# A change to a kernel

A Trainium2 kernel in raw Bass. Each change is traced through the code before it is run; then its result is given, and at the end why.

## The inputs

From the reference program:

~~~python
D_MODEL = 1024
BATCH = 1
SEQ = 512
DEPTH = 2
CHUNK = 64
N_MIXERS = 2
POOL_WINDOWS = (2, 4, 8, 16)
N_POOL_GROUPS = len(POOL_WINDOWS)
POOL_GROUP_DIM = D_MODEL // N_POOL_GROUPS
CONV_WIDTH = 3
D_FF = ((8 * D_MODEL // 3 + 255) // 256) * 256
N_SUB = 3
N_MOD = 3
RMS_EPS = 1e-6
N_POOL_LAYERS = (DEPTH + 1) // 2
N_CONV_LAYERS = DEPTH // 2
DEPTH_2 = 1
D_MIX = D_MODEL
SB_HEADS = 8
SB_HEAD_DIM = 64
D_SB = SB_HEADS * SB_HEAD_DIM
D_RG = D_MIX - D_SB
RG_BLOCKS = 8
RG_BLOCK_DIM = D_RG // RG_BLOCKS
CONV_WIDTH_2 = 4
RG_C = 8.0
D_IN_PROJ = 3 * D_SB + 2 * D_RG
Q_BLOCK = 128
PEER_HEADS = 8
PEER_N_KEYS = 128
PEER_N_EXPERTS = PEER_N_KEYS * PEER_N_KEYS
PEER_D_KEY = 256
PEER_HALF = PEER_D_KEY // 2
PEER_TOPK = 16
TOKEN_CHUNK = 128
EPS = 1e-6
_drawn_inputs = setup_inputs
def setup_inputs(seed=0):
    out = dict(first_inputs(seed))
    for name, value in second_inputs(seed + 1).items():
        if name != "x":
            out[name + "_2"] = value
    return out
def setup_inputs(seed=0):
    import zlib
    import numpy as np
    out = dict(_drawn_inputs(seed))
    spreads = {}
    factors = {'q_norm_2': 5.19,
     'k_norm_2': 5.398,
     'rg_b_a_2': 32.041,
     'rg_b_x_2': 8.0,
     'out_norm_sb_2': 9.241,
     'out_norm_rg_2': 9.088,
     'norm_ffn_2': 9.897}
    for name, (base, spread) in spreads.items():
        noise = np.random.default_rng([zlib.crc32(name.encode()), seed]).standard_normal(out[name].shape)
        drawn = base * np.exp(spread * noise) if base else spread * noise
        out[name] = __import__('jax').numpy.asarray(drawn.astype(out[name].dtype))
    for name, factor in factors.items():
        out[name] = (out[name] * factor).astype(out[name].dtype)
    return out
~~~

## The kernel

This version passes the check below. Parts that the changes do not touch are left out, as marked.

~~~python
import concourse.bass as bass
from concourse import mybir
import numpy as np
F32 = mybir.dt.float32
F32R = mybir.dt.float32r
BF16 = mybir.dt.bfloat16
U32 = mybir.dt.uint32
ALU = mybir.AluOpType
ACT = mybir.ActivationFunctionType
AXX = mybir.AxisListType.X
P = 128
T = 512
D = 1024
KT = D // P
FF = 2816
FT = FF // P
GB = 8
R = 4
LOOK = 3
SEG = {}
# ... lines 21 to 28 left out
    SEG[_name] = (_at, _n)
# ... lines 30 to 36 left out
N_GROUPS = _at
# ... lines 38 to 47 left out
                  ("b_a", 4), ("b_x", 4), ("lam", 4), ("out_gain", KT), ("norm_ffn", KT),
                  ("zero2", KT), ("eps2", 1)):
    SMALL2[_name] = _at
    _at += _n
N_SMALL2 = _at
HEADS = 8
# ... lines 54 to 60 stand in the diff
PH = 8
HP = 2 * PH
# ... lines 63 to 77 stand in the diff
def tiles_before(norms, n):
# ... lines 79 to 85 stand in the diff
    base = (nc.sbuf_base + 63) // 64 * 64
    raw = place("raw", 0, [P, R, GB, P], F32)
    whi = place("whi", 16, [P, R, GB, P], F32R)
    wlo = place("wlo", 32, [P, R, GB, P], F32R)
    x = place("x", 48, [P, KT, T], F32)
    hhi = place("hhi", 64, [P, KT, T], F32R)
# ... lines 92 to 152 left out
    sq_plain = place("sq_plain", 203.25, [P, N_PLAIN, P], F32)
# ... lines 154 to 163 left out
    cand = place("cand", 122, [P, PH, TOP * TOP], F32)
    rest2 = place("rest2", 130, [P, PH, TOP * TOP], F32)
    is_pos = place("is_pos", 138, [P, PH, TOP, TOP], BF16)
    prod = place("prod", 142, [P, PH, TOP, TOP], BF16)
    best_v = place("best_v", 190, [P, PH, TOP], F32)
    best_p = place("best_p", 190.5, [P, PH, TOP], U32)
    pos_u = place("pos_u", 191, [P, 2, PH, TOP], U32)
    pos_b = place("pos_b", 192, [P, 2, PH, TOP], BF16)
# ... lines 172 to 191 stand in the diff
    def sem(name):
        if name not in sems:
            sems[name] = nc.alloc_semaphore(name)
        return sems[name]
    const_landed = sem("const_landed")
    raw_landed = [sem(f"raw_landed{s}") for s in range(R)]
    hi_ready = sem("hi_ready")
    lo_ready = sem("lo_ready")
# ... lines 200 to 276 left out
    keys_ready = sem("keys_ready")
    qthi_ready = sem("qthi_ready")
    qt_ready = sem("qt_ready")
    scores_done = sem("scores_done")
    top_step = sem("top_step")
# ... lines 282 to 298 stand in the diff
    gelu_done = sem("gelu_done")
    we_mul = sem("we_mul")
    we_hi_ready = sem("we_hi_ready")
    we_ready = sem("we_ready")
    y_added = sem("y_added")
    def S(name, k=0, n=1):
        return small[:, SMALL[name] + k:SMALL[name] + k + n]
    def S2(name, k=0, n=1):
        return small2[:, SMALL2[name] + k:SMALL2[name] + k + n]
    def shift_of(n, k):
        return mod[:, 3 * n * KT + k:3 * n * KT + k + 1] if n < 6 else S2("zero2", k)
    def scale_of(n, k):
# ... lines 311 to 319 stand in the diff
    LATE = 7
    assert FT == BODY * BODIES + 2 and ADA_AT[0] + BODIES == LATE and ADA_AT[1] + BODIES == ADA_AT[2] and ADA_AT[2] + BODIES == 18
    SUB_NORM = {0: 0, 1: 2, 2: 3, 3: 5}
    n_groups = N_GROUPS
    with nc.Block() as block:
        @block.sync
        def _(sp):
            sp.dma_start(small[:, :], smalls).then_inc(const_landed, 16)
            sp.dma_start(mean_d[:, :], consts[:, 0:P]).then_inc(const_landed, 16)
            sp.dma_start(corr[:, :], consts[:, P:P + 32]).then_inc(const_landed, 16)
            sp.dma_start(x[:, :, :], xin).then_inc(const_landed, 16)
            def load(c, i, m):
                s = c % R
                if c >= R:
                    sp.wait_ge(lo_ready, at(c - R + 1, i, m))
                sp.dma_start(raw[:, s, :, :], stream[at(c, i, m)] if i is None else stream[bass.ds(i * m + c, 1)].rearrange("a p g n -> (a p) g n")).then_inc(raw_landed[s], 16)
# ... lines 336 to 347 left out
        def _(pool):
            def lo(c, i, m):
                s = c % R
                pool.wait_ge(hi_ready, at(c + 1, i, m))
                pool.tensor_tensor(wlo[:, s, :, :], raw[:, s, :, :], whi[:, s, :, :].bitcast(F32),
                                   ALU.subtract).then_inc(lo_ready, 1)
            def lo_range(first, last):
                n = (last - first) // R
                with pool.Fori(0, n) as i:
                    for j in range(first, first + R):
# ... lines 358 to 389 stand in the diff
                if c >= n_groups:
                    return
                s = c % R
                act.wait_ge(raw_landed[s], at(16 * (c // R + 1), i, 16 * m // R))
                if c >= R:
                    act.wait_ge(pe_groups, at(c - R + 1, i, m))
                act.activation(whi[:, s, :, :], raw[:, s, :, :], ACT.Copy).then_inc(hi_ready, 1)
# ... lines 397 to 415 left out
            def norm(n, h_out, src=x, t0=0, squared=0):
# ... lines 417 to 419 left out
                act.activation(std[:, :], psum[7][:, :], ACT.Sqrt, bias=S("eps") if n < 7 else S2("eps2")).then_inc(std_ready, 1)
                if h_out is not None:
                    for k in range(NORM_TILES[n]):
                        act.wait_ge(xn_ready, tiles_before(SCALED_NORMS, n) + k + 1)
                        h_out(n, k)
# ... lines 425 to 430 stand in the diff
                def tile(j, i, units=False):
                    g = g0 + 2 * j
                    t = FT * q + j
                    hi(g + LOOK, i, 2 * BODY)
                    hi(g + LOOK + 1, i, 2 * BODY)
                    act.wait_ge(pe_groups, at(g + 1, i, 2 * BODY))
                    if t >= 2:
                        act.wait_ge(u_mul, at(t - 1, i, BODY))
                    act.activation(silu[:, j % 2, :], psum[2 * (j % 2)][:, :], ACT.Silu).then_inc(silu_ready, 1)
                    act.wait_ge(u_mul, at(t + 1, i, BODY))
                    act.activation(uhi[:, j, :] if i is None else uhi[:, bass.ds(i * BODY + j, 1), :].rearrange("p a t -> p (a t)"), u32[:, j % 2, :], ACT.Copy).then_inc(uhi_ready, 1)
# ... lines 442 to 447 stand in the diff
                    for j in range(BODY, 2 * BODY):
                        tile(j, i, it0 is not None)
                for j in range(BODY * BODIES, FT):
                    tile(j, None)
                g1 = SEG[f"ffn{q}_out"][0]
                for half in range(2):
                    c = g1 + half * (FT // 2) + LOOK
# ... lines 455 to 465 left out
            for k in range(KT):
                act.dma_start(first_raw[:, k, :], ada[k, :, 0:4 * T]).then_inc(first_landed[k], 16)
# ... lines 468 to 481 left out
            def pool_round(k):
                act.wait_ge(pool_mixed, k + 1)
                act.activation(hhi[:, k, :], mix32[:, k % 2, :], ACT.Copy).then_inc(pool_hi, 1)
# ... lines 485 to 494 left out
            def conv_tile(j, i):
# ... lines 496 to 500 left out
                act.activation(cgate[:, j % 2, :], psum[3 * (j % 2)][:, :], ACT.Copy).then_inc(cgate_ready, 1)
# ... lines 502 to 504 left out
                act.activation(yhi[:, j, :], y32[:, j % 2, :], ACT.Copy).then_inc(yhi_ready, 1)
# ... lines 506 to 514 left out
            act.dma_start(small2[:, :], smalls2).then_inc(const2_landed, 16)
            act.dma_start(sq_plain[:, :, :], consts2[:, 0:N_PLAIN, :]).then_inc(const2_landed, 16)
            act.dma_start(round_raw[:, :], consts2[:, N_PLAIN:, :].rearrange("p a n -> p (a n)")).then_inc(const2_landed, 16)
# ... lines 518 to 543 left out
            def q_round(t):
                act.wait_ge(qn_ready, t + 1)
                dst = q_hi if t < CT else k_hi
# ... lines 547 to 591 left out
            for c in range(CT):
                act.activation(v_hi[:, c, :], psum[c][:, :], ACT.Copy).then_inc(vhi_ready, 1)
# ... lines 594 to 618 left out
            act.dma_start(key32[:, :, :], keys).then_inc(keys_landed, 16)
# ... lines 620 to 622 left out
            act.activation(key_hi[:, :, :], key32[:, :, :], ACT.Copy).then_inc(keys_hi, 1)
# ... lines 624 to 630 left out
            for t in range(HP):
# ... lines 632 to 635 left out
                act.activation(qt_hi[:, t % 2, :], psum[t % 2][:, :], ACT.Copy).then_inc(qthi_ready, 1)
            up = SEG["up"][0]
            def store_acts(m, i):
                act.wait_ge(gelu_done, at(m + 1, i, 4))
                dst = expert_acts[m] if i is None else expert_acts[bass.ds(i * 4 + m, 1)].rearrange("a n t -> (a n) t")
                act.dma_start(dst, act_out[:, m % 4, :]).then_inc(acts_stored[m % 4], 16)
            def column(m, i):
                hi(up + m + LOOK, i, 4)
                act.wait_ge(pe_groups, at(up + m + 1, i, 4))
                if m >= 4:
                    act.wait_ge(acts_stored[m % 4], at(16 * (m // 4), i, 16))
                act.activation(act_out[:, m % 4, :], psum[4 + m % 4][:, :], ACT.Gelu_apprx_tanh).then_inc(gelu_done, 1)
                if m:
                    store_acts(m - 1, i)
            def columns_run(m0, n):
                if m0 == 0:
                    for m in range(4):
                        column(m, None)
                    m0, n = 4, n - 4
# ... lines 655 to 696 stand in the diff
                    m = MB * b + j
                    if b:
                        hi(v_group(b - 1, j) + LOOK, i, 2 * MB)
                    if b < NB:
                        if m + 3 < NK:
                            load_column(m + 3, i)
                        act.wait_ge(we_mul, at(m + 1, i, 2 * MB))
# ... lines 704 to 720 stand in the diff
            with act.Fori(0, NB // 2 - 2) as i:
                out_step(2, i)
                out_step(3, i)
            for b in range(NB - 2, NB + 1):
                out_step(b, None)
        @block.vector
        def _(dve):
            def ada_units(c, n, i=None, m=0):
                acc = ada_accs[c // 8 % 2]
                for u in range(c, c + n):
# ... lines 731 to 734 left out
                    if k:
                        dve.wait_ge(ada_used, at(u, i, m))
                        dve.scalar_tensor_tensor(acc[:, :], ada_raw[:, u % 4, :], cond[:, k:k + 1], acc[:, :],
                                                 ALU.mult, ALU.add).then_inc(ada_used, 1)
# ... lines 739 to 741 left out
            def ada_finish(it, i=None, m=0):
                dve.wait_ge(ada_summed, at(it + 1, i, m))
                cols = mod[:, it * KT:(it + 1) * KT] if i is None else mod[:, bass.ds(i * KT + it * KT, KT)]
                bias = S("ada_b", it * KT, KT) if i is None else small[:, bass.ds(i * KT + (SMALL["ada_b"] + it * KT), KT)]
                dve.tensor_tensor(cols, psum[6][:, 0:KT], bias, ALU.add).then_inc(mod_ready, 1)
            def scales(n):
                dve.wait_ge(mod_ready, 3 * n + 2)
                dve.scalar_tensor_tensor(coef[:, 0, n * KT:(n + 1) * KT], mod[:, (3 * n + 1) * KT:(3 * n + 2) * KT], 1.0,
                                         S("norm_g", n * KT, KT), ALU.add, ALU.mult).then_inc(coef_ready, 1)
                dve.wait_ge(coef_ready, n + 1)
            def gates(n, factor):
                dve.wait_ge(mod_ready, 3 * n + 3)
                dst, gate = coef[:, 1, n * KT:(n + 1) * KT], mod[:, (3 * n + 2) * KT:(3 * n + 3) * KT]
                if isinstance(factor, float):
                    dve.tensor_scalar(dst, gate, factor, None, ALU.mult).then_inc(gate_ready, 1)
                else:
                    dve.tensor_tensor(dst, gate, factor, ALU.mult).then_inc(gate_ready, 1)
                dve.wait_ge(gate_ready, n + 1)
            def add_square(n, k):
                s0 = tiles_before(ALL_NORMS, n)
                dve.wait_ge(sq_ready, s0 + k + 1)
                if k:
                    dve.wait_ge(sq_used, s0 + k)
                    dve.tensor_tensor(sqsum[:, :], sqsum[:, :], sq[:, k % 2, :], ALU.add).then_inc(sq_used, 1)
# ... lines 766 to 771 left out
            def norm_rest(n, src=x, t0=0):
# ... lines 773 to 776 left out
                for k in range(NORM_TILES[n]):
                    dve.wait_ge(hhi_ready, tiles_before(SPLIT_NORMS, n) + k + 1)
                    dve.scalar_tensor_tensor(hlo[:, k + o_k, :], h32[:, k + o_k, :], shift_of(n, k), hhi[:, k + o_k, :].bitcast(F32),
                                             ALU.add, ALU.subtract).then_inc(h_ready, 1)
            def ffn(q):
# ... lines 782 to 784 left out
                def tile(j, i):
                    g = g0 + 2 * j
                    t = FT * q + j
                    dve.wait_ge(silu_ready, at(t + 1, i, BODY))
                    dve.wait_ge(pe_groups, at(g + 2, i, 2 * BODY))
                    if t >= 2:
                        dve.wait_ge(uhi_ready, at(t - 1, i, BODY))
                    dve.tensor_tensor(u32[:, j % 2, :], silu[:, j % 2, :], psum[2 * (j % 2) + 1][:, :],
                                      ALU.mult).then_inc(u_mul, 1)
                    dve.wait_ge(uhi_ready, at(t + 1, i, BODY))
                    if i is None:
                        a, b = uhi[:, j, :], ulo[:, j, :]
                    else:
                        a, b = (z[:, bass.ds(i * BODY + j, 1), :].rearrange("p a t -> p (a t)") for z in (uhi, ulo))
                    dve.tensor_tensor(b, u32[:, j % 2, :], a.bitcast(F32), ALU.subtract).then_inc(u_ready, 1)
# ... lines 800 to 861 left out
            def pool_mix(k):
# ... lines 863 to 868 left out
                while sft < w:
                    lo = 2 * sft - 1
                    dst = bufs[b]
# ... lines 872 to 1039 left out
            def take_o(h):
                dve.wait_ge(pv_done, CT * (h + 1))
                rows = slice(64 * (h % 2), 64 * (h % 2) + 64)
                dve.tensor_copy(o[rows, h // 2, :], psum[4 + h % 2][rows, :]).then_inc(o_ready, 1)
            for u, (h, i) in enumerate(UNITS):
                n = T - P * i
                buf, cols = sp[:, u % 2, 0:n], slice(ATT_OFF[i], ATT_OFF[i] + n)
# ... lines 1047 to 1049 left out
                dve.scalar_tensor_tensor(buf, psum[u % 4][:, 0:n], 0.0, buf, ALU.max, ALU.add).then_inc(sp_ready, 1)
                dve.wait_ge(sp_ready, 2 * u + 1)
                dve.tensor_tensor(sp[:, u % 2, 0:P], sp[:, u % 2, 0:P], sq_plain[:, MASK, :], ALU.mult).then_inc(sp_ready, 1)
# ... lines 1053 to 1055 left out
                dve.tensor_copy(l_hi[:, h % 2, cols], buf).then_inc(lhi_ready, 1)
                dve.wait_ge(lhi_ready, u + 1)
                dve.tensor_tensor(l_lo[:, h % 2, cols], buf, l_hi[:, h % 2, cols].bitcast(F32), ALU.subtract).then_inc(l_ready, 1)
# ... lines 1059 to 1066 left out
            dve.tensor_tensor(key_lo[:, :, :], key32[:, :, :], key_hi[:, :, :].bitcast(F32), ALU.subtract).then_inc(keys_ready, 1)
            g0 = SEG["mix_out"][0]
            for k in range(KT):
                dve.wait_ge(pe_groups, g0 + k + 1)
                dve.tensor_tensor(x[:, k, :], psum[k][:, :], x[:, k, :], ALU.add).then_inc(x_ready, 1)
# ... lines 1072 to 1075 left out
            dve.tensor_copy(iota_b[:, :], sq_plain[:, IOTA, :]).then_inc(iota_ready, 1)
# ... lines 1077 to 1079 left out
            def top(ins):
                tops[0] += 1
                ins.then_inc(top_step, 1)
            def best_keys(t):
                h, half = t // 2, t % 2
# ... lines 1085 to 1100 left out
            for t in range(HP + 1):
                if t < HP:
                    dve.wait_ge(qthi_ready, t + 1)
                    dve.tensor_tensor(qt_lo[:, t % 2, :], psum[t % 2][:, :], qt_hi[:, t % 2, :].bitcast(F32), ALU.subtract).then_inc(qt_ready, 1)
# ... lines 1105 to 1107 left out
            tops_done()
            steps = [0]
            def sel(ins):
                steps[0] += 1
                ins.then_inc(sel_step, 1)
            def seld():
# ... lines 1114 to 1139 stand in the diff
                seld()
                sel(dve.tensor_copy(pos_b[:, :, :, :], pos_u[:, :, :, :]))
                seld()
                for half in range(2):
                    sel(dve.tensor_tensor(is_pos[:, :, :, :], iota_b[:, 0:TOP].unsqueeze(1).unsqueeze(1).to_broadcast(grid),
                                          pos_b[:, half, :, :].unsqueeze(3).to_broadcast(grid), ALU.is_equal))
                    seld()
# ... lines 1147 to 1154 stand in the diff
                sel(dve.tensor_reduce(esum[:, 0, :], expo[:, :, :], AXX, ALU.add))
# ... lines 1156 to 1200 stand in the diff
                        if m >= 2:
                            dve.wait_ge(we_ready, at(m - 1, i, 2 * MB))
                        dve.tensor_tensor(we32[:, m % 2, :], act_in[:, m % 4, :], g_ring[:, m % 4, :], ALU.mult).then_inc(we_mul, 1)
                        dve.wait_ge(we_hi_ready, at(m + 1, i, 2 * MB))
                        if b >= 2 and j == 0:
                            dve.wait_ge(pe_groups, at(v_group(b - 2, KT - 1) + 1, i, 2 * MB))
                        dve.tensor_tensor(we[:, b % 2, 1, j, :], we32[:, m % 2, :], we[:, b % 2, 0, j, :].bitcast(F32),
                                          ALU.subtract).then_inc(we_ready, 1)
                    if b:
                        dve.wait_ge(pe_groups, at(v_group(b - 1, j) + 1, i, 2 * MB))
# ... lines 1211 to 1217 stand in the diff
                out_step(3, i)
            out_step(NB, None)
        @block.tensor
        def _(pe):
            def three(bank, s, b, rhi, rlo, start, stop, last=None):
                pe.matmul(bank, whi[:, s, b, :], rhi, start=start, stop=False)
                pe.matmul(bank, whi[:, s, b, :], rlo, start=False, stop=False)
                return pe.matmul(bank, wlo[:, s, b, :], rhi, start=False, stop=stop)
            def row_group(bank, c, i=None, m=0, hi=None, lo=None, first=None, ready=h_ready):
                hi = hhi if hi is None else hi
                lo = hlo if lo is None else lo
                pe.wait_ge(lo_ready, at(c + 1, i, m))
                for k in range(GB):
                    if first is not None:
                        pe.wait_ge(ready, first + k + 1)
                    mm = three(bank, c % R, k, hi[:, k, :], lo[:, k, :], k == 0, k == GB - 1)
                mm.then_inc(pe_groups, 1)
            def first_pair(banks, c, first):
                pe.wait_ge(lo_ready, c + 2)
                for k in range(GB):
                    pe.wait_ge(hhi_ready, first + k + 1)
# ... lines 1239 to 1242 left out
                for k in range(GB):
                    pe.wait_ge(h_ready, first + k + 1)
                    for g in range(2):
                        mm = pe.matmul(banks[g][:, :], whi[:, (c + g) % R, k, :], hlo[:, k, :], start=False, stop=k == GB - 1)
                        if k == GB - 1:
                            mm.then_inc(pe_groups, 1)
            def ada_sums(it, i=None, m=0):
# ... lines 1250 to 1252 left out
                for c in range(KT):
                    acc = ada_accs[c // 4]
                    mm = pe.matmul(psum[6][:, c:c + 1], acc[:, (c % 4) * P:(c % 4 + 1) * P], one_col[:, :], start=True, stop=True)
                mm.then_inc(ada_summed, 1)
# ... lines 1257 to 1260 left out
            def ffn(q, h_first):
                g0 = SEG[f"ffn{q}_in"][0]
                it0 = ADA_AT.get(q)
                def tile(j, i):
                    t = FT * q + j
                    if j >= 2:
                        pe.wait_ge(u_mul, at(t - 1, i, BODY))
                    row_group(psum[2 * (j % 2)][:, :], g0 + 2 * j, i, 2 * BODY)
                    row_group(psum[2 * (j % 2) + 1][:, :], g0 + 2 * j + 1, i, 2 * BODY)
# ... lines 1270 to 1281 left out
                if it0 is not None:
                    pe.wait_ge(mod_ready, it0 + BODIES)
                g1 = SEG[f"ffn{q}_out"][0]
                def out_group(half, f, i):
# ... lines 1286 to 1288 left out
                    last = i is None and f == FT // 2 - 1
# ... lines 1290 to 1293 left out
                    for d in range(4):
                        for a in range(2):
                            mm = three(psum[4 - 4 * half + d][:, :], c % R, a * 4 + d, *tiles[a],
# ... lines 1297 to 1313 left out
            for c in range(2 * KT):
                mm = pe.matmul(psum[6][:, c:c + 1], first_acc[:, c * P:(c + 1) * P], one_col[:, :], start=True, stop=True)
# ... lines 1316 to 1319 left out
            for g in range(4):
# ... lines 1321 to 1324 left out
                for o in range(2):
                    for k in range(2):
                        mm = three(psum[2 * g + o][:, :], c % R, (g % 2) * 4 + o * 2 + k, hhi[:, 2 * g + k, :], hlo[:, 2 * g + k, :],
# ... lines 1328 to 1368 left out
            c0 = SEG["gates"][0]
            pe.wait_ge(lo_ready, c0 + 1)
            for c in range(CT):
# ... lines 1372 to 1376 left out
                for part in range(2):
                    mm = three(psum[2 * (c % 2) + part][:, :], c0 % R, 2 * c + part, xc_hi[:, c, :], xc_lo[:, c, :], True, True)
# ... lines 1379 to 1385 left out
            for c in range(CT):
                s = (g0 + c) % R
                pe.wait_ge(lo_ready, g0 + c + 1)
                for a in range(2):
                    k = 2 * c + a
                    rh, rl = (w[:, s, 4 * a:4 * a + 4, :].rearrange("p b n -> p (b n)") for w in (whi, wlo))
                    for st in range(CT):
                        cols = slice(st * P, st * P + P)
                        pe.matmul(psum[st][:, :], hhi[:, k, cols], rh, start=k == 0, stop=False)
                        pe.matmul(psum[st][:, :], hlo[:, k, cols], rh, start=False, stop=False)
                        mm = pe.matmul(psum[st][:, :], hhi[:, k, cols], rl, start=False, stop=k == KT - 1)
# ... lines 1397 to 1449 left out
            def keyed_scores(t):
                pe.wait_ge(qt_ready, t + 1)
                if t >= 2:
                    pe.wait_ge(top_step, 5 * TT * (t - 1))
                for tt in range(TT):
                    cols = slice(tt * P, (tt + 1) * P)
# ... lines 1456 to 1458 left out
                    mm = pe.matmul(out, qt_lo[:, t % 2, cols], key_hi[:, t, :], start=False, stop=True)
                mm.then_inc(scores_done, 1)
# ... lines 1461 to 1469 left out
            up = SEG["up"][0]
            def column(m, i):
                if m >= 4:
                    pe.wait_ge(gelu_done, at(m - 3, i, 4))
                row_group(psum[4 + m % 4][:, :], up + m, i, 4)
            def columns_run(m0, n):
                if m0 == 0:
                    for m in range(4):
                        column(m, None)
                    m0, n = 4, n - 4
# ... lines 1480 to 1517 stand in the diff
                    if b:
# ... lines 1519 to 1525 stand in the diff
            with pe.Fori(0, NB // 2 - 1) as i:
                down(2, i)
                down(3, i)
def columns(v):
    return np.ascontiguousarray(np.asarray(v).reshape(-1, P).T)
def rows_as_groups(w):
    w = np.asarray(w)
    n = w.shape[1] // P
    return w.reshape(KT, P, n, P).transpose(2, 1, 0, 3)
def layout(x, c, ada_w, ada_b, norm_g, ffn_w_in, ffn_w_out, pool_w, pool_scale, conv_w_in, conv_w, conv_w_out, final_g,
           norm_mix_2, w_in_2, q_norm_2, k_norm_2, conv_w_2, conv_b_2, rg_w_a_2, rg_b_a_2, rg_w_x_2, rg_b_x_2, rg_lambda_2,
           out_norm_sb_2, out_norm_rg_2, w_out_2, norm_ffn_2, peer_w_query_2, peer_sub_keys_2, peer_u_2, peer_v_2):
    A = np.asarray
# ... lines 1539 to 1558 left out
        for part, w in enumerate((rg_w_a_2, rg_w_x_2)):
# ... lines 1560 to 1571 left out
    sub_keys = np.ascontiguousarray(A(peer_sub_keys_2)[0].reshape(HP, NK, P).transpose(2, 0, 1))
    stream = np.concatenate(parts)
    ada = A(ada_w).reshape(2 * KT, P, 9 * D)
    smalls = np.concatenate([columns(A(c)), columns(A(ada_b)), columns(A(norm_g)), columns(A(pool_scale)), columns(A(conv_w)),
                             columns(A(final_g)), np.zeros((P, KT), np.float32), np.full((P, 1), 1e-6, np.float32)], 1)
    corr = np.concatenate([w / np.arange(1, w) for w in (2, 4, 8, 16)] + [np.zeros(6)])
    consts = np.concatenate([np.full((P, P), 1 / D), np.tile(corr, (P, 1))], 1).astype(np.float32)
    xin = np.ascontiguousarray(A(x)[0].T.reshape(KT, P, T).transpose(1, 0, 2))
    twice = lambda g: np.tile(A(g).reshape(64, 1), (2, 1))
    smalls2 = np.concatenate([columns(A(norm_mix_2)), twice(q_norm_2), twice(k_norm_2), columns(A(conv_w_2)), columns(A(conv_b_2)),
                              columns(A(rg_b_a_2)), columns(A(rg_b_x_2)), columns(A(rg_lambda_2)),
                              columns(A(out_norm_sb_2)), columns(A(out_norm_rg_2)), columns(A(norm_ffn_2)),
# ... lines 1584 to 1593 stand in the diff
    nc = bacc.Bacc("TRN2", target_bir_lowering=False, num_devices=1)
    arrays, args = {}, []
    for name, a in layout(**inputs).items():
        arrays[name + "_dram"] = a
        args.append(nc.dram_tensor(name + "_dram", a.shape, mybir.dt.from_np(a.dtype), kind="ExternalInput").ap())
    args.append(nc.dram_tensor("out_dram", (P, KT, T), F32, kind="ExternalOutput").ap())
    build(nc, *args)
# ... lines 1601 to 1603 left out
~~~

## The check

Each version is built for the chip and then run in the instruction-level simulator with its race detector on. The run must end, and the outputs must be finite and agree with the reference within bounds. A version can fail by a data race, a semaphore race, a deadlock, NaN or inf, wrong values, a read of memory that it has not written, or a refusal by the build. The simulator fills memory that was never written with NaN and refuses most reads of bytes that still belong to an earlier tile.

## Change 1, to the kernel above

~~~diff
--- before.py
+++ after.py
@@ -54,7 +54,7 @@
 QK_BANK = (4, 5, 2, 3)
 CT = 4
 N_PLAIN = 5
-BLK, MASK, MEAN_H, IDENT, IOTA = range(N_PLAIN)
+BLK, MASK, MEAN_H, TOKEN, IOTA = range(N_PLAIN)
 TRI, ONES, IDENT_R, FAR = range(4)
 ATT_OFF = [0, 512, 896, 1152]
 ATT_COLS = 1280
@@ -63,15 +63,11 @@
 NK = 128
 TOP = 16
 TT = T // P
-TC = 8
 MB = 8
 NB = NK // MB
 LEAD = 8
-CHUNKS = P // TC
-GAP = 8
-assert TT * (LEAD + CHUNKS + GAP) == NK and LEAD % 4 == GAP % 4 == CHUNKS % 4 == 0
+ZERO_M = 6
 LOWEST = -3.0e38
-EARLY = NK // 2
 UNITS = [(h, i) for h in range(HEADS) for i in reversed(range(CT))]
 def at(c, i, m):
     return c if i is None else i * m + c
@@ -79,7 +75,7 @@
     return sum(NORM_TILES[m] for m in norms if m < n)
 def v_group(b, d):
     return SEG["down"][0] + MB * b + d
-def build(nc, stream, ada, smalls, consts, smalls2, consts2, keys, xin, out):
+def build(nc, stream, ada, smalls, consts, smalls2, consts2, keys, zeros, xin, out):
     KB = 1024
     def place(name, kib, shape, dt):
         return nc.alloc_sbuf_tensor_at(name, shape, dt, offset=base + int(kib * KB))
@@ -172,20 +168,18 @@
     below = place("below", 192.5, [P, PH, TOP], F32)
     expo = place("expo", 193, [P, PH, TOP], F32)
     esum = place("esum", 193.5, [P, 2, PH], F32)
-    chosen = place("chosen", 194, [P, 3, PH * TOP], F32)
-    left = place("left", 195.5, [P, 2, P], F32)
+    chosen = place("chosen", 194, [P, 2, PH * TOP], F32)
+    row_t = place("row_t", 195.5, [P, PH * TOP], F32)
     iota_b = place("iota_b", 202, [P, P], BF16)
-    hot_n = place("hot_n", 177, [P, 2, TC, P], BF16)
-    hot_m = place("hot_m", 181, [P, 2, TC, P], BF16)
-    hot_w = place("hot_w", 185, [P, 2, 3, TC, P], BF16)
-    pick = place("pick", 197, [P, 5, T], BF16)
-    spread = place("spread", 100, [P, NK, P], F32)
-    g_ring = place("g_ring", 172, [P, 4, T], F32)
+    cell = place("cell", 197, [P, TT, PH * TOP], U32)
+    pay = place("pay", 199, [P, TT, PH * TOP], F32)
+    g_ring = place("g_ring", 184, [P, 4, T], F32)
     act_out = place("act_out", 164, [P, 4, T], F32)
-    act_in = place("act_in", 185, [P, 4, T], F32)
-    we32 = place("we32", 181, [P, 2, T], F32)
+    act_in = place("act_in", 172, [P, 4, T], F32)
+    we32 = place("we32", 180, [P, 2, T], F32)
     we = place("we", 100, [P, 2, 2, MB, T], F32R)
-    expert_weights = nc.dram_tensor("expert_weights", (TT, P, NK, P), F32).ap()
+    expert_weights = nc.dram_tensor("expert_weights", (NK, P, T), F32).ap()
+    weight_cells = expert_weights.rearrange("m n (t a) -> (m n t) a", a=1)
     expert_acts = nc.dram_tensor("expert_acts", (NK, P, T), F32).ap()
     psum = [nc.alloc_psum_tensor(f"bank{b}", [P, T], F32) for b in range(8)]
     sems = {}
@@ -282,17 +276,10 @@
     sel_step = sem("sel_step")
     below_ready = sem("below_ready")
     exp_ready = sem("exp_ready")
-    chosen_ready = sem("chosen_ready")
-    turned = sem("turned")
-    pick_step = sem("pick_step")
+    gain_ready = sem("gain_ready")
+    zeroed = sem("zeroed")
+    scattered = sem("scattered")
     iota_ready = sem("iota_ready")
-    hot_mark = sem("hot_mark")
-    hot_ready = sem("hot_ready")
-    hot_third = sem("hot_third")
-    hot_used = sem("hot_used")
-    spread_ready = sem("spread_ready")
-    spilled = sem("spilled")
-    spilled_late = sem("spilled_late")
     acts_stored = [sem(f"acts_stored{s}") for s in range(4)]
     a_landed = [sem(f"a_landed{s}") for s in range(4)]
     g_landed = [sem(f"g_landed{s}") for s in range(4)]
@@ -311,9 +298,6 @@
         if n < 6:
             return coef[:, 0, n * KT + k:n * KT + k + 1]
         return S2("norm_mix", k) if n == 7 else S2("norm_ffn", k) if n == 10 else S2("out_gain", k + (4 if n == 9 else 0))
-    def hot_column(part, c, i):
-        cols = pick[:, part, TC * c:TC * c + TC] if i is None else pick[:, part, bass.ds(i * (4 * TC) + TC * c, TC)]
-        return cols.unsqueeze(2).to_broadcast([P, TC, P])
     BODY = 4
     BODIES = FT // BODY
     ADA_AT = {0: 2, 1: 8, 2: 13}
@@ -358,32 +342,16 @@
                         lo(j, i, R)
                 for c in range(first + n * R, last):
                     lo(c, None, 0)
-            up = SEG["up"][0]
-            lo_range(0, up + LOOK)
-            def third_rows(c, i):
-                pool.wait_ge(hot_mark, at(c + 1, i, 4))
-                if c >= 2:
-                    pool.wait_ge(hot_used, at(c - 1, i, 4))
-                pool.tensor_tensor(hot_w[:, c % 2, 2, :, :], hot_m[:, c % 2, :, :], hot_column(4, c, i), ALU.mult).then_inc(hot_third, 1)
-            def columns_run(m0, n):
-                with pool.Fori(0, n // 4) as i:
-                    for m in range(m0, m0 + 4):
-                        lo(up + m + LOOK, i, 4)
-            columns_run(0, TT * LEAD)
+            lo_range(0, SEG["up"][0] + LOOK)
+            pool.wait_ge(zeroed, 16 * FT)
             for tt in range(TT):
-                m0 = TT * LEAD + tt * (CHUNKS + GAP)
-                c0 = tt * CHUNKS
-                if tt == 0:
-                    for k in range(4):
-                        third_rows(c0 + k, None)
-                        lo(up + m0 + k + LOOK, None, 0)
-                    m0, c0 = m0 + 4, c0 + 4
-                with pool.Fori(0, CHUNKS // 4 - (tt == 0)) as i:
-                    for k in range(4):
-                        third_rows(c0 + k, i)
-                        lo(up + m0 + k + LOOK, i, 4)
-                columns_run(TT * LEAD + tt * (CHUNKS + GAP) + CHUNKS, GAP)
-            lo_range(up + NK + LOOK, n_groups)
+                pool.wait_ge(gain_ready, tt + 1)
+                for h in range(PH):
+                    for r in range(TOP):
+                        e = h * TOP + r
+                        pool.indirect_dma_start(weight_cells, bass.IndirectOffsetOnAxis(ap=cell[:, tt, e:e + 1], axis=0),
+                                                pay[:, tt, e:e + 1], None, compute_op=ALU.add).then_inc(scattered, 16)
+                    pool.wait_ge(scattered, 16 * TOP * (PH * tt + h + 1))
         @block.scalar
         def _(act):
             def hi(c, i=None, m=0):
@@ -425,6 +393,13 @@
             def h_high(n, k):
                 o_k = k + (4 if n == 9 else 0)
                 act.activation(hhi[:, o_k, :], h32[:, o_k, :], ACT.Identity, bias=shift_of(n, k)).then_inc(hhi_ready, 1)
+            def zero_fill(j, i):
+                m0 = ZERO_M * j
+                n = ZERO_M if j < BODY * BODIES else (NK - ZERO_M * BODY * BODIES) // 2
+                if j >= BODY * BODIES:
+                    m0 = ZERO_M * BODY * BODIES + n * (j - BODY * BODIES)
+                dst = expert_weights[m0:m0 + n] if i is None else expert_weights[bass.ds(i * (ZERO_M * BODY) + m0, n)]
+                act.dma_start(dst.rearrange("m n t -> n m t"), zeros[0:n].rearrange("m n t -> n m t")).then_inc(zeroed, 16)
             def ffn(q):
                 g0 = SEG[f"ffn{q}_in"][0]
                 it0 = ADA_AT.get(q)
@@ -442,6 +417,8 @@
                     if units:
                         for k in range(4):
                             ada_load(16 * it0 + 4 * j + k, i, 16)
+                    if q == 3:
+                        zero_fill(j, i)
                 for j in range(BODY):
                     tile(j, None, it0 is not None)
                 with act.Fori(0, BODIES - 1) as i:
@@ -655,42 +632,20 @@
                 with act.Fori(0, n // 4) as i:
                     for m in range(m0, m0 + 4):
                         column(m, i)
-            def take_rows(c, i, cols):
-                act.wait_ge(hot_used, at(c + 1, i, 4))
-                for half in range(2):
-                    k = cols + 4 * half
-                    dst = spread[:, :, bass.ds(i * (4 * TC) + k, 4)]
-                    act.activation(dst.rearrange("p m t -> p t m"), psum[2 * (c % 2) + half][:, :].rearrange("p (t m) -> p t m", t=4), ACT.Copy).then_inc(spread_ready, 1)
             for tt in range(TT):
                 columns_run(tt * LEAD, LEAD)
                 act.wait_ge(below_ready, tt + 1)
                 act.activation(expo[:, :, :], below[:, :, :], ACT.Exp).then_inc(exp_ready, 1)
-            for tt in range(TT):
-                m0 = TT * LEAD + tt * (CHUNKS + GAP)
-                if tt:
-                    act.wait_ge(spilled, 16 * tt)
-                with act.Fori(0, CHUNKS // 4) as i:
-                    for k in range(4):
-                        column(m0 + k, i)
-                        take_rows(CHUNKS * tt + k, i, TC * k)
-                act.wait_ge(spread_ready, 2 * CHUNKS * (tt + 1))
-                if tt < TT - 1:
-                    act.dma_start(expert_weights[tt], spread[:, :, :]).then_inc(spilled, 16)
-                else:
-                    act.dma_start(expert_weights[tt][:, 0:EARLY, :], spread[:, 0:EARLY, :]).then_inc(spilled, 16)
-                    act.dma_start(expert_weights[tt][:, EARLY:NK, :], spread[:, EARLY:NK, :]).then_inc(spilled_late, 16)
-                if tt < TT - 1:
-                    columns_run(m0 + CHUNKS, GAP)
+            columns_run(TT * LEAD, NK - TT * LEAD - 4)
             def load_column(m, i):
                 s = m % 4
                 if m >= 4:
                     act.wait_ge(we_mul, at(m - 3, i, 2 * MB))
                 if i is None:
-                    g, a = expert_weights[:, :, m, :].rearrange("a n t -> n a t"), expert_acts[m]
+                    g, a = expert_weights[m], expert_acts[m]
                 else:
-                    g = expert_weights[:, :, bass.ds(i * (2 * MB) + m, 1), :].rearrange("a n m t -> n a (m t)")
-                    a = expert_acts[bass.ds(i * (2 * MB) + m, 1)].rearrange("a n t -> (a n) t")
-                act.dma_start(g_ring[:, s, :].rearrange("p (a t) -> p a t", a=TT), g).then_inc(g_landed[s], 16)
+                    g, a = (z[bass.ds(i * (2 * MB) + m, 1)].rearrange("a n t -> (a n) t") for z in (expert_weights, expert_acts))
+                act.dma_start(g_ring[:, s, :], g).then_inc(g_landed[s], 16)
                 act.dma_start(act_in[:, s, :], a).then_inc(a_landed[s], 16)
             def out_step(b, i, js=range(MB)):
                 for j in js:
@@ -704,17 +659,15 @@
                         if b >= 2 and j == 0:
                             act.wait_ge(pe_groups, at(v_group(b - 2, KT - 1) + 1, i, 2 * MB))
                         act.activation(we[:, b % 2, 0, j, :], we32[:, m % 2, :], ACT.Copy).then_inc(we_hi_ready, 1)
-            columns_run(NK - GAP, GAP // 2)
-            act.wait_ge(spilled, 16 * TT)
+            act.wait_ge(scattered, 16 * TT * PH * TOP)
             for k in range(4):
                 act.wait_ge(acts_stored[k], 16 * 3)
             for m in range(3):
                 load_column(m, None)
-            for k in range(GAP // 2):
-                column(NK - GAP // 2 + k, None)
+            for k in range(4):
+                column(NK - 4 + k, None)
                 out_step(0, None, range(2 * k, 2 * k + 2))
             store_acts(NK - 1, None)
-            act.wait_ge(spilled_late, 16)
             for k in range(4):
                 act.wait_ge(acts_stored[k], 16 * NK // 4)
             out_step(1, None)
@@ -1114,26 +1067,38 @@
                 dve.wait_ge(sel_step, steps[0])
             sel(dve.tensor_copy(top_b[:, :, :, :, :], top_i[:, :, :, :, :]))
             dve.wait_ge(iota_ready, 1)
+            up = SEG["up"][0]
+            def lo(c, i=None, m=0):
+                s = c % R
+                dve.wait_ge(hi_ready, at(c + 1, i, m))
+                dve.tensor_tensor(wlo[:, s, :, :], raw[:, s, :, :], whi[:, s, :, :].bitcast(F32), ALU.subtract).then_inc(lo_ready, 1)
             def best_pairs(tt):
                 grid = [P, PH, TOP, TOP]
+                ahead = up + LEAD * tt + LOOK
                 seld()
+                lo(ahead)
                 sel(dve.tensor_tensor(cand[:, :, :].rearrange("p h (a b) -> p h a b", a=TOP),
                                       top_v[:, :, 0, tt, :].unsqueeze(3).to_broadcast(grid),
                                       top_v[:, :, 1, tt, :].unsqueeze(2).to_broadcast(grid), ALU.add))
                 seld()
                 for h in range(PH):
                     sel(dve.max(best_v[:, h, 0:8], cand[:, h, :]))
+                lo(ahead + 1)
                 seld()
                 for h in range(PH):
                     sel(dve.match_replace(rest2[:, h, :], best_v[:, h, 0:8], cand[:, h, :], LOWEST))
                     sel(dve.max_index(best_p[:, h, 0:8], best_v[:, h, 0:8], cand[:, h, :]))
+                    if h == PH // 2:
+                        lo(ahead + 2)
                 seld()
                 for h in range(PH):
                     sel(dve.max(best_v[:, h, 8:16], rest2[:, h, :]))
+                lo(ahead + 3)
                 seld()
                 dve.tensor_tensor(below[:, :, :], best_v[:, :, :], best_v[:, :, 0:1].to_broadcast([P, PH, TOP]), ALU.subtract).then_inc(below_ready, 1)
                 for h in range(PH):
                     sel(dve.max_index(best_p[:, h, 8:16], best_v[:, h, 8:16], rest2[:, h, :]))
+                lo(ahead + 4)
                 seld()
                 sel(dve.tensor_scalar(pos_u[:, 0, :, :], best_p[:, :, :], 4, None, ALU.logical_shift_right))
                 sel(dve.tensor_scalar(pos_u[:, 1, :, :], best_p[:, :, :], 15, None, ALU.bitwise_and))
@@ -1147,8 +1112,7 @@
                     sel(dve.tensor_tensor(prod[:, :, :, :], is_pos[:, :, :, :],
                                           top_b[:, :, half, tt, :].unsqueeze(2).to_broadcast(grid), ALU.mult))
                     seld()
-                    if half == 0 and tt:
-                        dve.wait_ge(turned, tt)
+                    lo(ahead + 5 + half)
                     sel(dve.tensor_reduce(chosen[:, half, :].rearrange("p (h r) -> p h r", h=PH), prod[:, :, :, :], AXX, ALU.add))
                     seld()
                 dve.wait_ge(exp_ready, tt + 1)
@@ -1156,45 +1120,26 @@
                 seld()
                 sel(dve.reciprocal(esum[:, 1, :], esum[:, 0, :]))
                 seld()
-                dve.tensor_tensor(chosen[:, 2, :].rearrange("p (h r) -> p h r", h=PH), expo[:, :, :],
-                                  esum[:, 1, :].unsqueeze(2).to_broadcast([P, PH, TOP]), ALU.mult).then_inc(chosen_ready, 1)
-            picks = [0]
-            def pk(ins):
-                picks[0] += 1
-                ins.then_inc(pick_step, 1)
-                dve.wait_ge(pick_step, picks[0])
-            def take_turned(tt):
-                cols = slice(tt * P, (tt + 1) * P)
-                dve.wait_ge(turned, tt + 1)
-                w = psum[0][:, 2 * P:3 * P]
-                pk(dve.tensor_copy(pick[:, 0:2, cols], psum[0][:, 0:2 * P].rearrange("p (a t) -> p a t", a=2)))
-                pk(dve.tensor_copy(pick[:, 2, cols], w))
-                pk(dve.tensor_tensor(left[:, 0, :], w, pick[:, 2, cols], ALU.subtract))
-                pk(dve.tensor_copy(pick[:, 3, cols], left[:, 0, :]))
-                pk(dve.tensor_tensor(left[:, 1, :], left[:, 0, :], pick[:, 3, cols], ALU.subtract))
-                pk(dve.tensor_copy(pick[:, 4, cols], left[:, 1, :]))
+                lo(ahead + 7)
+                sel(dve.tensor_scalar(row_t[:, :], chosen[:, 0, :], float(T), sq_plain[:, TOKEN, tt:tt + 1], ALU.mult, ALU.add))
+                seld()
+                sel(dve.scalar_tensor_tensor(cell[:, tt, :], chosen[:, 1, :], float(NK * T), row_t[:, :], ALU.mult, ALU.add))
+                seld()
+                dve.tensor_tensor(pay[:, tt, :].rearrange("p (h r) -> p h r", h=PH), expo[:, :, :],
+                                  esum[:, 1, :].unsqueeze(2).to_broadcast([P, PH, TOP]), ALU.mult).then_inc(gain_ready, 1)
+            dve.wait_ge(lo_ready, up + LOOK)
             for tt in range(TT):
                 best_pairs(tt)
-                take_turned(tt)
-            def rows(c, i):
-                s = c % 2
-                if c >= 2:
-                    dve.wait_ge(hot_used, at(c - 1, i, 4))
-                    dve.wait_ge(hot_third, at(c - 1, i, 4))
-                numbers = iota_b[:, :].unsqueeze(1).to_broadcast([P, TC, P])
-                dve.tensor_tensor(hot_m[:, s, :, :], numbers, hot_column(1, c, i), ALU.is_equal).then_inc(hot_mark, 1)
-                dve.tensor_tensor(hot_n[:, s, :, :], numbers, hot_column(0, c, i), ALU.is_equal).then_inc(hot_ready, 1)
-                dve.wait_ge(hot_mark, at(c + 1, i, 4))
-                for part in range(2):
-                    dve.tensor_tensor(hot_w[:, s, part, :, :], hot_m[:, s, :, :], hot_column(2 + part, c, i), ALU.mult).then_inc(hot_ready, 1)
-            for c in range(4):
-                rows(c, None)
-            with dve.Fori(0, T // TC // 4 - 1) as i:
-                for c in range(4, 8):
-                    rows(c, i)
-            def out_step(b, i):
-                for j in range(MB):
+            first = up + LOOK + TT * LEAD
+            last = up + NK + LOOK - 4
+            with dve.Fori(0, (last - first) // R) as i:
+                for c in range(first, first + R):
+                    lo(c, i, R)
+            def out_step(b, i, js=range(MB)):
+                for j in js:
                     m = MB * b + j
+                    if b and v_group(b - 1, j) + LOOK < n_groups:
+                        lo(v_group(b - 1, j) + LOOK, i, 2 * MB)
                     if b < NB:
                         dve.wait_ge(g_landed[m % 4], at(16 * (m // 4 + 1), i, 16 * 2 * MB // 4))
                         dve.wait_ge(a_landed[m % 4], at(16 * (m // 4 + 1), i, 16 * 2 * MB // 4))
@@ -1211,7 +1156,9 @@
                         if b >= 2:
                             dve.wait_ge(y_added, at(KT * (b - 2) + j + 1, i, 2 * KT))
                         dve.tensor_tensor(x[:, j, :], psum[j][:, :], x[:, j, :], ALU.add).then_inc(y_added, 1)
-            out_step(0, None)
+            for k in range(4):
+                lo(last + k)
+                out_step(0, None, range(2 * k, 2 * k + 2))
             out_step(1, None)
             with dve.Fori(0, NB // 2 - 1) as i:
                 out_step(2, i)
@@ -1480,38 +1427,7 @@
                 with pe.Fori(0, n // 4) as i:
                     for m in range(m0, m0 + 4):
                         column(m, i)
-            def sums(c, i):
-                s = c % 2
-                pe.wait_ge(hot_ready, at(3 * (c + 1), i, 12))
-                pe.wait_ge(hot_third, at(c + 1, i, 4))
-                if c >= 2:
-                    pe.wait_ge(spread_ready, at(2 * (c - 1), i, 8))
-                for k in range(TC):
-                    out = psum[2 * s + k // 4][:, (k % 4) * P:(k % 4 + 1) * P]
-                    for part in range(3):
-                        mm = pe.matmul(out, hot_n[:, s, k, :], hot_w[:, s, part, k, :], start=part == 0, stop=part == 2)
-                mm.then_inc(hot_used, 1)
-            for tt in range(TT):
-                columns_run(tt * LEAD, LEAD)
-                pe.wait_ge(chosen_ready, tt + 1)
-                if tt:
-                    pe.wait_ge(pick_step, 6 * tt)
-                for part in range(3):
-                    mm = pe.matmul(psum[0][:, part * P:(part + 1) * P], chosen[:, part, :], sq_plain[:, IDENT, :], start=True, stop=True)
-                mm.then_inc(turned, 1)
-            for tt in range(TT):
-                m0 = TT * LEAD + tt * (CHUNKS + GAP)
-                c0 = tt * CHUNKS
-                if tt == 0:
-                    for k in range(4):
-                        column(m0 + k, None)
-                        sums(c0 + k, None)
-                    m0, c0 = m0 + 4, c0 + 4
-                with pe.Fori(0, CHUNKS // 4 - (tt == 0)) as i:
-                    for k in range(4):
-                        column(m0 + k, i)
-                        sums(c0 + k, i)
-                columns_run(TT * LEAD + tt * (CHUNKS + GAP) + CHUNKS, GAP)
+            columns_run(0, NK)
             def down(b, i):
                 pe.wait_ge(we_ready, at(MB * (b + 1), i, 2 * MB))
                 for d in range(KT):
@@ -1519,7 +1435,6 @@
                         pe.wait_ge(y_added, at(KT * (b - 1) + d + 1, i, 2 * KT))
                     row_group(psum[d][:, :], v_group(b, d), i, 2 * MB,
                               hi=we[:, b % 2, 0, :, :], lo=we[:, b % 2, 1, :, :])
-            pe.wait_ge(spread_ready, 2 * T // TC)
             pe.wait_ge(gelu_done, NK)
             down(0, None)
             down(1, None)
@@ -1584,10 +1499,10 @@
                               np.zeros((P, KT), np.float32), np.full((P, 1), 1e-6, np.float32)], 1)
     r = np.arange(P)
     key, query = r[:, None], r[None, :]
-    consts2 = np.stack([(key // 64 == query // 64) / 64.0, key < query, np.full((P, P), 1 / 512), key == query, np.tile(r, (P, 1)),
+    consts2 = np.stack([(key // 64 == query // 64) / 64.0, key < query, np.full((P, P), 1 / 512), r[:, None] + P * np.minimum(r, TT - 1)[None, :], np.tile(r, (P, 1)),
                         -1.0 * (key >= query), -np.ones((P, P)), key == query, np.where(key < query, 0.0, -1e30)], 1).astype(np.float32)
     return {"stream": stream, "ada": ada, "smalls": smalls, "consts": consts, "smalls2": smalls2, "consts2": consts2,
-            "keys": sub_keys, "xin": xin}
+            "keys": sub_keys, "zeros": np.zeros((ZERO_M, P, T), np.float32), "xin": xin}
 def kernel(**inputs):
     import concourse.bacc as bacc
     from concourse.bass_utils import run_bass_kernel_spmd
~~~

### Trace

1. The diff in order.
- Constants: `IDENT` becomes `TOKEN`; `TC`, `CHUNKS`, `GAP`, `EARLY` go; `ZERO_M = 6` comes; `build` gains `zeros`.
- Buffers: `chosen` shrinks to two parts; `row_t` 195.5, `cell` 197, `pay` 199 are new; `g_ring`, `act_in`, `we32` move to 184, 172, 180; `expert_weights` becomes (NK, P, T) with the flat view `weight_cells`.
- Semaphores: `gain_ready`, `zeroed`, `scattered` replace the hot, turned and spilled ones.
- Pool: the low-part work stops at `up + LOOK`; then indirect accumulating DMAs.
- Scalar: `zero_fill` in ffn 3; `take_rows` and spills go; the tail has four late columns.
- Vector: `lo` is spread through `best_pairs`, a loop and `out_step`; `cell` and `pay` are computed.
- PE: one-hot sums and the turn go; `columns_run(0, NK)`.
- Host: token constant, `zeros`.

2. Does the zero fill cover the tensor? FT = 22, BODY = 4, BODIES = 5. j = 0..3 fills m 0..23. The loop j = 4..7, `i * 24 + 6j`, starts at 24 for i = 0 and ends at 72 + 42 + 6 = 120 for i = 3. j = 20 gives m0 = 120, n = 4; j = 21 gives 124. All 128 rows are written once. Increments are 22 × 16 = 352, equal to `pool.wait_ge(zeroed, 16 * FT)`. Several are in flight on one semaphore, but the wait is for the grand total, and the Trainium skill's DMA page says only the full count means the data landed.

3. Cell arithmetic. `row_t` = first key × 512 + TOKEN column; that column at tt is r + 128·tt, the token number. `cell` = second key × 65536 + `row_t`. In (m, n, t) this is m = second key, n = first key, as the old `hot_m` (part 1) and `hot_n` (part 0) gave. The maximum is 127·65536 + 127·512 + 511 = 8388607, below 2^24, so fp32 is exact and it lies in bounds. Key numbers up to 127 are exact in bf16.

4. Can two accumulates hit one cell at once? Within one DMA the 128 partitions are 128 tokens, so t differs. The 16 DMAs of one head are one token's 16 distinct pairs (`match_replace` removes the first eight before the second eight), so cells differ. Different heads may share an expert: `pool.wait_ge(scattered, 16 * TOP * (PH * tt + h + 1))` comes after each head, 256, 512, ..., 8192, always the total issued. That meets the skill's warning about accumulating DMAs on the same bytes.

5. Are the operands ready? The `cell` write increments `sel_step`, and `seld()` waits for it before `pay`, which increments `gain_ready`. Pool waits `gain_ready` tt + 1. Each tt has its own slice of `cell` and `pay`. `cell` is 197–199 and `pay` 199–201, inside the old `pick` extent of 197–202. Every write of `chosen`, `row_t` and `esum` is followed by `seld()` before its reader.

6. A removed wait: DVE used to wait `turned` after the last read of `expo`. Can the exp of tt + 1 overwrite `expo` while `pay` reads it? ACT waits `below_ready` tt + 2, incremented by a later DVE instruction after several `seld()` waits on instructions behind `pay`. The skill says VectorE is strict FIFO, and a following op starts only when the pipe is empty or nearly so, so the completed later chain puts the `pay` read behind it.

7. Who increments `lo_ready`? Pool gives the first up + 3, and `dve.wait_ge(lo_ready, up + LOOK)` precedes DVE's first increment. The two writers never interleave. DVE groups: tt = 0 covers up+3..up+10 (offsets 0, 1, 2, 3, 4, 5, 6, 7); tt = 3 ends at up+34. The loop starts at up+35 and runs (127 − 35) / 4 = 23 trips to up+126; `lo(last + k)` gives up+127..up+130. `out_step(1)` starts at down+3, and down+3 is up+131 if the segments are adjacent; the old `lo_range(up + NK + LOOK, n_groups)` shows that same continuation. b = 16 stops by the `n_groups` test. The count is whole.

8. Deadlock in the lead columns? ACT column m calls `hi(up+m+3)`, needing PE groups up to up+m−1. DVE `lo(up+3)` needs column 0. PE group up+7 needs `lo(ahead + 4)`, which needs the hi of column 4; that precedes `exp_ready`. ACT exp 0 follows column 7, which needs PE group up+7. `lo(ahead + 7)` = up+10 comes after the exp wait, and its hi is in column 7, already past. tt = 1 repeats this with 8 added. No cycle.

9. The tail. ACT does columns 32..123 (23 trips), then waits `scattered` 8192. DVE meanwhile reaches `lo(up+127)`, whose hi is in column 124. ACT then runs `out_step(0)` j = 0, 1, needing `we_mul` 1, 2, which DVE gives after that `lo`. k = 1: hi up+128 in column 125, and DVE then does `lo(up+128)`. In its scatter loop Pool waits only on `gain_ready` and its own DMAs. Column 127 needs `lo(up+127)`, given. No cycle.

10. The main steps. DVE `lo(v_group(b-1, j) + 3)` needs a hi that waits PE through v_group(b−1, j−1); DVE already waited that group in the previous j, and for j = 0, from b = 2 on, in step b − 1; for b = 1 ACT already waited it in column 127. At i = 6 the b = 3 body reaches down + 122, inside the stream. `wlo` reuse is ordered by hi's `pe_groups` wait and then `hi_ready`.

11. Moved buffers. `act_out` 164–172, `act_in` 172–180, `we32` 180–184, `g_ring` 184–192. `g_ring` slot 3 overlaps `best_v`, `best_p` and `pos_u` at 190–192. Its load follows `scattered` 8192, which follows `gain_ready` 4 and all readers. `we` at 100–164 overlaps `cand` to `prod`, written after the same point. Old hot buffers and rings used these bytes too.

12. PSUM. Banks 0–3 lost the `spread_ready` wait; `down(0)` waits `we_ready` 8, long after the DVE score reads. Banks 4–7 are guarded by `gelu_done` NK. Columns reuse a bank after `gelu_done` m − 3.

13. Loads. Early `load_column` reaches m = 10; `acts_stored` ≥ 48 on each slot covers m 0..11, and column m's own store wait keeps one store per slot in flight. Weights are contiguous rows after the scatter. The returned dictionary order `keys`, `zeros`, `xin` matches `build`.

14. Legality. GpSimd issues the accumulate and indirect work, as the skill requires; no PSUM operand is given to Pool. Scalars are a float and a `[P, 1]` fp32 slice. How finely the race detector resolves sixteen scatters in flight cannot be read here, and uses of `IDENT` in omitted lines are unseen.

15. Weighing: nothing printed fails. The riskiest access is the set of accumulates into `weight_cells`, closed by the per-head `scattered` wait and distinct cells inside a head. The forecast is a pass, the residual risk being a detector that sees those scatters as overlapping.

Verdict before the run: it passes the check (chance of passing: 73 in 100).

### Result

The version passed the check. It also gave the right result on a Trainium2 chip.

## Why change 1 passed

A near version failed with a data race:

~~~text
RaceCondition: Single-core race (core 0)
WRITE(g_ring_143) without proper synchronization with prior op WRITE(we_147) which is DVE instruction #1872, but this WRITE is only synchronized with DVE instructions through #1871. The current op is SDMA packets on HWDGE queue of Activation (qActDynamicHW) engines 0,1,2,3,4,5,6,7,8,9,10,11,12,13,14,15 (#450 on engine 0).
Prior Instruction I-9160 : DVE TensorTensor wait:S[we_hi_ready]>=13 out=[dt.float32r@we_147_set+14336:[[16384, 128], [1, 512]]] in=[dt.float32@we32_146_set:[[1024, 128], [1, 512]], dt.float32@we_147_set+10240:[[16384, 128], [1, 512]]] op=AluOpType.subtract  update:S[we_ready]++1
[cut]
~~~

From that version to this one:

~~~diff
--- before.py
+++ after.py
@@ -174,5 +174,5 @@
     cell = place("cell", 197, [P, TT, PH * TOP], U32)
     pay = place("pay", 199, [P, TT, PH * TOP], F32)
-    g_ring = place("g_ring", 156, [P, 4, T], F32)
+    g_ring = place("g_ring", 184, [P, 4, T], F32)
     act_out = place("act_out", 164, [P, 4, T], F32)
     act_in = place("act_in", 172, [P, 4, T], F32)
~~~

The place that could most easily break is where `g_ring` sits. `we` at 100 holds 2·2·8·512 fp32 values, 64 KiB, so it spans 100–164. The passing line `g_ring = place("g_ring", 184, [P, 4, T], F32)` spans 184–192, clear of `we`, `act_in` (172–180) and `we32` (180–184).

The near version puts it at 156–164, on `we[:, 1, 1, 4:8, :]`. The message's offset 14336 elements is 56 KiB, so 156: the low-part write for m = 12, the DVE instruction waiting `we_hi_ready` >= 13. The racing write is likely `load_column(16)` into slot 0, which waits `act.wait_ge(we_mul, at(m - 3, i, 2 * MB))`, here 13. That count proves the multiply for m = 12 done, likely #1871. The subtract writing `we` follows it as #1872.

The rule comes from the code and the message: the `we_mul` wait before a load proves the multiply that read the ring slot, not the subtract that writes `we` after it, so with this wait the ring must not share bytes with `we`. At 184, slot 3 still shares 190–192 with `best_v`, `best_p` and `pos_u`. `act.wait_ge(scattered, 16 * TT * PH * TOP)`, 8192, orders the loads after their last use.

This version also gave the right result on the chip. The near version on a chip: not run.

The trace in hindsight. Step 11 decided it: it placed `g_ring` at 184–192 and `we` at 100–164, and closed the overlap with the selection buffers by the 8192 wait. It did not note that `we_mul` would not protect bytes shared with `we`. Step 7 assumed the segments adjacent, and step 14 left `IDENT` uses in omitted lines open. The simulator pass settles that the checker accepts sixteen scatters in flight within a head, and that the build accepts the indirect accumulate. Why the scatters are safe rests on the distinct cells and per-head wait of step 4.

To carry over. When a ring buffer is moved, work out its byte range against every buffer live with it, and check that the ring's reuse wait covers all users of shared bytes. Here `we_mul` fires before the write of `we` that follows the multiply, so it does not cover that write.
